# A change to a kernel

A Trainium2 kernel in raw Bass. Each change is traced through the code before it is run; then its result is given, and at the end why.

## The inputs

From the reference program:

~~~python
D_MODEL = 2048
BATCH = 1
SEQ = 256
DEPTH = 2
GRID_W = 64
D_MIX = D_MODEL
N_MIXERS = 4
D_GROUP = D_MIX // N_MIXERS
HEAD_DIM = 64
N_NA_HEADS = D_GROUP // HEAD_DIM
N_RET_HEADS = D_GROUP // HEAD_DIM
N_FFT_GROUPS = 4
FFT_GROUP_DIM = D_GROUP // N_FFT_GROUPS
NA_KH_MAX = 8
NA_KW = 16
RET_CHUNK = 128
CONV_WIDTH = 31
ROPE_BASE = 10000.0
EPS = 1e-6
N_IN_PIECES = 13
D_IN = N_IN_PIECES * D_GROUP
CTX_LEN = 256
N_MIXERS_2 = 2
N_POOL_LAYERS = (DEPTH + N_MIXERS_2 - 1) // N_MIXERS_2
N_MLA_LAYERS = DEPTH // N_MIXERS_2
POOL_WIDTH = D_MODEL
POOL_GROUPS = 4
POOL_GROUP_DIM = POOL_WIDTH // POOL_GROUPS
POOL_WINDOWS = (2, 4, 8, 16)
MLA_HEADS = 16
Q_LORA_RANK = 512
KV_LORA_RANK = 512
QK_NOPE_DIM = 128
QK_ROPE_DIM = 64
V_HEAD_DIM = 128
MLA_WIDTH = MLA_HEADS * V_HEAD_DIM
MLA_IN_WIDTH = Q_LORA_RANK + KV_LORA_RANK + QK_ROPE_DIM + MLA_WIDTH
MLA_SCALE = (QK_NOPE_DIM + QK_ROPE_DIM) ** -0.5
Q_BLOCK = 128
NORM_EPS = 1e-6
_drawn_inputs = setup_inputs
def setup_inputs(seed=0):
    out = dict(first_inputs(seed))
    for name, value in second_inputs(seed + 1).items():
        if name != "x":
            out[name + "_2"] = value
    return out
def setup_inputs(seed=0):
    import zlib
    import numpy as np
    out = dict(_drawn_inputs(seed))
    spreads = {}
    factors = {'norm_g': 8.0,
     'b_ada': 5.537,
     'na_rel_bias': 8.0,
     'conv_b': 8.0,
     'conv_ln_g': 8.0,
     'conv_ln_b': 8.0,
     'final_g': 29.602,
     'ada_b_2': 11.691,
     'pool_b_grp_2': 42.521,
     'mla_q_norm_2': 10.513,
     'post_norm_2': 3.232,
     'pool_scale_2': 4.172,
     'mla_kv_norm_2': 3.258}
    for name, (base, spread) in spreads.items():
        noise = np.random.default_rng([zlib.crc32(name.encode()), seed]).standard_normal(out[name].shape)
        drawn = base * np.exp(spread * noise) if base else spread * noise
        out[name] = __import__('jax').numpy.asarray(drawn.astype(out[name].dtype))
    for name, factor in factors.items():
        out[name] = (out[name] * factor).astype(out[name].dtype)
    return out
~~~

## The kernel

This version passes the check below. Parts that the changes do not touch are left out, as marked.

~~~python
from contextlib import ExitStack
import numpy as np
import concourse.bass as bass
from concourse import mybir
F32 = mybir.dt.float32
F32R = mybir.dt.float32r
ALU = mybir.AluOpType
ACT = mybir.ActivationFunctionType
AX_X = mybir.AxisListType.X
ds = bass.ds
P = 128
D = 2048
KT = D // P
SEQ = 256
TT = SEQ // P
DEPTH = 2
GRP = 512
NCH = GRP // P
HEADS = 8
HD = 64
GRID_W = 64
NA_KW = 16
TAB_R, TAB_C = 15, 31
TAPS = 31
HALO = TAPS // 2
PADDED = SEQ + 2 * HALO
EPS = 1e-6
MASKED = -1.0e30
RING = 4
SLOT_K = 2
BLK = KT // SLOT_K
ADA_W = 1024
ADA_SLOTS = KT
ADA_RING = 3
PIECES = [("na_q", 2, 1), ("na_k", 3, 1), ("na_v", 4, 0), ("ret_q", 6, 1), ("ret_k", 7, 1), ("ret_v", 8, 0),
          ("fft_x", 0, 0), ("cv_a", 10, 1), ("cv_b", 11, 1), ("na_g", 5, 1), ("cv_g", 12, 1), ("fft_g", 1, 1),
          ("ret_g", 9, 1)]
LINKS = 2 * 8 + 8 + 4 + 1
NAMES = [p[0] for p in PIECES]
NP_ = len(PIECES)
NFIN = 5
SMALL_STEP = 2 * NP_
OUT_STEP = SMALL_STEP + 1
STEPS = OUT_STEP + 2 * (D // GRP)
# ... lines 45 to 51 stand in the diff
for name_, n_ in [("c", 16), ("c2", 16), ("cctx", 16), ("norm_g", 32), ("pre", 32), ("b_ada", 192),
                  ("final_g", 16), ("post", 32), ("conv_b", 8), ("ln_g", 8), ("ln_b", 8), ("conv_w", 248),
                  ("b_grp", 16), ("p_scale", 16), ("q_norm", 4), ("kv_norm", 4), ("logit", 32)]:
    COLS[name_] = NCOL
    NCOL += n_
CUR = {}
CURW = 0
for name_, base_, per_, shift_, n_ in [("conv_w", "conv_w", 124, 0, 124), ("conv_b", "conv_b", 4, 0, 4),
                                       ("ln_g", "ln_g", 4, 0, 4), ("ln_b", "ln_b", 4, 0, 4),
                                       ("b_gate", "b_ada", 48, 32, 16), ("b_next", "b_ada", 48, 48, 32),
                                       ("norm_next", "norm_g", 16, 16, 16), ("lgam", None, 16, 0, 16),
                                       ("c_next", None, 16, 0, 16)]:
    CUR[name_] = (CURW, base_, per_, shift_, n_)
    CURW += n_
CTX = 256
ALL = SEQ + CTX
AT = ALL // P
POOL_WINDOWS = (2, 4, 8, 16)
MLA_HEADS = 16
PAIRS = MLA_HEADS // 2
NOPE, ROPE, VD = 128, 64, 128
LORA = 512
UQ_W = 2 * (NOPE + ROPE)
UKV_W = 2 * (NOPE + VD)
MLA_SCALE = float((NOPE + ROPE) ** -0.5)
POOL_STAGES = [s for g in range(4) for s in (("u", g, 8, 6), ("gate", g, 8, 8), ("grp", g, 2, 2))]
POOL_STAGES += [("out", q, 8, 8) for q in range(4)]
MLA_STAGES = [("ckv", 0, 8, 8), ("cq", 0, 8, 8), ("kr", 0, 2, 2), ("g", 0, 8, 8), ("g", 1, 8, 6), ("g", 2, 8, 0),
              ("g", 3, 8, 0)]
POOL0 = DEPTH * SLOTS_A
MLA0 = POOL0 + sum(s[2] for s in POOL_STAGES)
PAIR0 = MLA0 + sum(s[2] for s in MLA_STAGES)
MLA_OUT0 = PAIR0 + 4 * PAIRS
ADA_POOL0 = (4 + 6 * DEPTH) * ADA_SLOTS
ADA_MLA0 = ADA_POOL0 + 6 * ADA_SLOTS
# ... lines 87 to 113 left out
def pack(parts):
# ... lines 115 to 118 left out
    return at, np.ascontiguousarray(np.concatenate(list(parts.values()), 1).astype(np.float32))
# ... lines 120 to 145 left out
def program(nc, x, w_in, w_small, w_out, ada_w, cols_d, rel_d, tab_d, ctx_in, pool_in, pool_grp, pool_out, mla_in,
            mla_uq, mla_ukv, mla_out, pool_tab_d, rope_tab_d, x_save, out):
    TAB, _ = shape_tables()
    TABW = tab_d.shape[1]
    with ExitStack() as ctx:
# ... lines 151 to 157 left out
        ada_raw = sb("ada_raw", [P, ADA_RING, ADA_W])
# ... lines 159 to 174 left out
        nv = sb("nv", [P, TT * GRP], where=phase_a)
        rq = sb("rq", [P, NCH * SEQ], where=phase_a)
        rk = sb("rk", [P, NCH * SEQ], where=phase_a)
        rv = sb("rv", [P, TT * GRP], where=phase_a)
# ... lines 179 to 217 left out
        x2 = xs[:, :].rearrange("p (t n) -> p t n", t=TT)
# ... lines 219 to 265 left out
        ada_landed = [sem(f"ada_landed{r}") for r in range(ADA_RING)]
        ada_used = sem("ada_used")
        ada_cols = sem("ada_cols")
        ada_read = sem("ada_read")
# ... lines 270 to 283 left out
        ft_uv, ft_uv_sb, ft_y, ft_hi, ft_lo = (sem("ft_" + n) for n in ("uv", "uv_sb", "y", "hi", "lo"))
# ... lines 285 to 288 left out
        o_hi, o_lo = sem("o_hi"), sem("o_lo")
        x_back = sem("x_back")
        dg_ok, row_ps, row_ok = sem("dg_ok"), sem("row_ps"), sem("row_ok")
        mod_ok, rot, halo, na_sum, gated, dch_l = (sem(n) for n in ("mod_ok", "rot", "halo", "na_sum", "gated", "dch_l"))
        cur_ok = sem("cur_ok")
        res_ok, x_saved = sem("res_ok"), sem("x_saved")
        fin_n, fin_x, stored = sem("fin_n"), sem("fin_x"), sem("stored")
# ... lines 296 to 311 left out
        def layer_slots():
            for _, piece, _ in PIECES:
                for s in range(BLK):
                    yield "in", piece * GRP, s
# ... lines 316 to 318 left out
            for q in range(D // GRP):
                for s in OUT_ORDER:
                    yield "out", q * GRP, s
        @block.sync
        def _(sp):
# ... lines 324 to 329 left out
            with sp.Fori(0, DEPTH) as l:
                for g, (kind, at, s) in enumerate(layer_slots()):
                    if not (at == 0 and s == 0 and kind != "small"):
                        sp.wait_ge(w_lo, l * SLOTS_A + g + 1)
                    if kind == "in":
                        src = w_in_v[:, ds(l, 1), SLOT_K * s:SLOT_K * s + SLOT_K, at:at + GRP]
                    elif kind == "small":
                        src = small_v[:, ds(l, 1), NCH * at + SLOT_K * s:NCH * at + SLOT_K * s + SLOT_K, :]
                    else:
                        src = out_v[:, ds(l, 1), SLOT_K * s:SLOT_K * s + SLOT_K, at:at + GRP]
# ... lines 340 to 354 left out
            for kind, i, n, _ in POOL_STAGES:
                for s in range(n):
                    k = slice(SLOT_K * s, SLOT_K * s + SLOT_K)
                    at = i * GRP + (D if kind == "gate" else 0)
                    load(g, pgr[i, :, k, :] if kind == "grp" else (pout if kind == "out" else pin)[:, k, at:at + GRP])
                    g += 1
            for kind, i, n, _ in MLA_STAGES:
                for s in range(n):
                    k = slice(SLOT_K * s, SLOT_K * s + SLOT_K)
# ... lines 364 to 369 left out
                    else:
                        at = {"cq": 0, "ckv": LORA, "g": 2 * LORA + ROPE + i * GRP}[kind]
                        load(g, min_[:, k, at:at + GRP])
# ... lines 373 to 383 left out
            for q in range(4):
                for s in range(BLK):
                    load(g, mout[:, SLOT_K * s:SLOT_K * s + SLOT_K, q * GRP:(q + 1) * GRP])
                    g += 1
        @block.gpsimd
        def _(pool):
            pool.memset(ones[:, :], 1.0).then_inc(set_up, 1)
            pool.memset(ada_acc[:, :, :], 0.0).then_inc(w_lo, RING)
            pool.memset(small[:, :], 0.0).then_inc(w_used, RING)
            pool.memset(mod[:, :, :], 0.0).then_inc(ada_used, ADA_RING)
            pool.memset(csil[:, :, :], 0.0).then_inc(set_up, 1)
            pool.wait_ge(w_lo, RING)
            pool.wait_ge(w_used, RING)
            pool.wait_ge(ada_used, ADA_RING)
            pool.memset(ones[:, :], 1.0).then_inc(set_up, 1)
            pool.dma_start(x2, x.rearrange("(t p) n -> p t n", p=P)).then_inc(x_in, 16)
            pool.dma_start(x_save, x).then_inc(stored, 16)
            ada_v = ada_w.rearrange("l (k p) n -> p (l k) n", p=P)
            def ada_load(i, l, piece, k, count):
                pool.wait_ge(ada_used, count + 1)
                pool.dma_start(ada_raw[:, i % ADA_RING, :].unsqueeze(1),
                               ada_v[:, ds(l * KT + k, 1), piece * ADA_W:(piece + 1) * ADA_W]
                               ).then_inc(ada_landed[i % ADA_RING], 16)
            for i in range(4 * ADA_SLOTS):
                ada_load(i, 0, i // ADA_SLOTS, i % ADA_SLOTS, i)
            pool.wait_ge(stored, 16)
            for l in range(DEPTH):
                if l:
                    pool.wait_ge(cv_lo, l)
                for h in range(HEADS):
                    for par in range(2):
                        src = bass.AP(rel_d.tensor,
# ... lines 416 to 433 stand in the diff
            pool.dma_start(save_v, x2).then_inc(stored, 16)
            pool.wait_ge(stored, 32 + 64 * DEPTH)
            pool.wait_ge(row_ok, 4 * DEPTH + 4)
            pool.dma_start(x4[:, 0:TT, :], save_v).then_inc(b_in, 16)
            pool.dma_start(x4[:, TT:AT, :], ctx_v).then_inc(b_in, 16)
            pool.dma_start(ptab[:, :], pool_tab_d).then_inc(b_in, 16)
            pool.dma_start(pid[:, :], rope_tab_d[:, 2 * SEQ + P:2 * SEQ + 2 * P]).then_inc(b_in, 16)
            for i in range(6 * ADA_SLOTS):
                j = i // ADA_SLOTS
                ada_load(ADA_POOL0 + i, *((2, 4 + j) if j < 2 else (3, j - 2)), i % ADA_SLOTS, ADA_POOL0 + i)
            pool.wait_ge(p_sc, 1)
            for q in range(4):
                if q:
                    pool.wait_ge(t_add, 4 * q)
                a = slice(q * GRP, (q + 1) * GRP)
                pool.dma_start(ub[:, 0:TT, :], save_v[:, :, a]).then_inc(t_x, 16)
                pool.dma_start(ub[:, TT:AT, :], ctx_v[:, :, a]).then_inc(t_x, 16)
            pool.wait_ge(t_add, 16)
            pool.dma_start(save_v, x4[:, 0:TT, :]).then_inc(t_save, 16)
            pool.dma_start(rtab[:, :], rope_tab_d).then_inc(t_save, 16)
            for i in range(2 * ADA_SLOTS):
                n = ADA_MLA0 + i
                ada_load(n, 3, 4 + i // ADA_SLOTS, i % ADA_SLOTS, n)
            pool.wait_ge(p_olo, 16)
            pool.dma_start(x4[:, 0:TT, :], save_v).then_inc(x_back, 16)
            pool.wait_ge(t_add, 16 + 8)
            pool.dma_start(out.rearrange("(t p) n -> p t n", p=P), x4[:, 0:TT, :]).then_inc(stored, 16)
            pool.wait_ge(stored, 48 + 64 * DEPTH)
        @block.tensor
        def _(pe):
            def mm3(dst, ah, al, bh, bl, start, stop):
# ... lines 465 to 467 left out
            def slot(g, count, turned, bank0, k0, first, last, act_h, act_l):
                r = g % RING
                pe.wait_ge(w_lo, count + RING + 1)
                for kk in range(SLOT_K):
                    a, z = first and kk == 0, last and kk == SLOT_K - 1
                    k = k0 + kk
                    if turned:
                        for j in range(NCH):
                            w = slice(kk * 512 + j * P, kk * 512 + (j + 1) * P)
                            mm = mm3(ps[:, bank0 + j // 2, (j % 2) * SEQ:(j % 2 + 1) * SEQ], wh[:, r, w], wl[:, r, w],
                                     act_h[:, k, :], act_l[:, k, :], a and j % 2 == 0, z)
                    else:
                        w = slice(kk * 512, (kk + 1) * 512)
                        for t in range(TT):
                            tk = slice(t * P, (t + 1) * P)
                            mm = mm3(ps[:, bank0 + t, :], act_h[:, k, tk], act_l[:, k, tk], wh[:, r, w], wl[:, r, w],
                                     a, z)
                mm.then_inc(w_used, 1)
            def ada_columns(n, bank_=7):
                pe.wait_ge(ada_used, (n + 1) * ADA_SLOTS + ADA_RING)
                if not (isinstance(n, int) and n == 0):
                    pe.wait_ge(ada_read, n)
                for v in range(2):
                    for j in range(8):
                        c = 256 + v * 8 + j
                        mm = pe.matmul(ps[:, bank_, c:c + 1], ada_acc[:, v, j * P:(j + 1) * P], ones[:, 0:1],
                                       start=True, stop=True)
                mm.then_inc(ada_cols, 1)
            pe.wait_ge(set_up, 3)
            pe.wait_ge(consts_in, 32)
            for n in range(4):
                ada_columns(n)
            with pe.Fori(0, DEPTH) as l:
                pe.wait_ge(xn_ok, l + 1)
                for n in range(8):
                    if n == 0:
                        pe.wait_ge(ada_read, l * 6 + 4)
                    for kk in range(2):
                        for t in range(TT):
                            k = 2 * n + kk
# ... lines 508 to 513 stand in the diff
                        pe.wait_ge(na_pt, l * HEADS + h + 1)
                        if h >= 2 and h % 2 == 0:
                            pe.wait_ge(na_out, l * 4 + h // 2)
                        lo = 64 * (h % 2)
                        for kt in range(TT):
                            mm = pe.matmul(ps[lo:lo + 64, 6, 0:SEQ], nv_[:, kt, h * HD:(h + 1) * HD],
                                           ptr[:, h % 2, kt * SEQ:(kt + 1) * SEQ], start=kt == 0, stop=kt == TT - 1)
                        mm.then_inc(na_pv, 1)
                    h = t - NA0 - 1
                    if 0 <= h < HEADS:
                        pe.wait_ge(na_probs, l * HEADS + h + 1)
                        if h:
                            pe.wait_ge(na_pt, l * HEADS + h)
                        for kt in range(TT):
                            for i in range(TT):
                                mm = pe.transpose(ps[:, 5, kt * SEQ + i * P:kt * SEQ + (i + 1) * P],
                                                  sp_[:, h % 2, i * SEQ + kt * P:i * SEQ + (kt + 1) * P], ident)
                        mm.then_inc(na_turned, 1)
                    h = t - NA0
                    if 0 <= h < HEADS:
                        if h == 0:
                            pe.wait_ge(piece_out, l * NP_ + 3)
                        else:
                            pe.wait_ge(na_biased, l * HEADS + h)
                        lo = 64 * (h % 2)
                        q_, k_ = chunks(nq), chunks(nk)
                        for i in range(TT):
                            mm = pe.matmul(ps[:, 4, i * SEQ:(i + 1) * SEQ],
                                           q_[lo:lo + 64, h // 2, i * P:(i + 1) * P],
                                           k_[lo:lo + 64, h // 2, :], start=True, stop=True)
                        mm.then_inc(na_scores, 1)
                    h = t - RET0 - 2
                    if 0 <= h < HEADS and h % 2:
                        pe.wait_ge(rt_sq, l * 4 + h // 2 + 1)
                        if h > 1:
                            pe.wait_ge(rt_var, l * 4 + h // 2)
                        pe.matmul(ps[:, 5, 0:SEQ], tb("head_mean"), sq_t, start=True, stop=True).then_inc(rt_ssq, 1)
                    h = t - RET0 - 1
                    if 0 <= h < HEADS:
                        pe.wait_ge(rt_p, l * HEADS + h + 1)
                        if h >= 2 and h % 2 == 0:
                            pe.wait_ge(rt_out, l * 4 + h // 2)
                        if h == 0:
                            pe.wait_ge(na_out, l * 4 + 4)
                        lo = 64 * (h % 2)
                        for kt in range(TT):
                            mm = pe.matmul(ps[lo:lo + 64, 6, 0:SEQ], rv_[:, kt, h * HD:(h + 1) * HD],
                                           rp[:, h % 2, kt * SEQ:(kt + 1) * SEQ], start=kt == 0, stop=kt == TT - 1)
                        mm.then_inc(rt_pv, 1)
                    h = t - RET0
                    if 0 <= h < HEADS:
                        if h == 0:
                            pe.wait_ge(piece_fin, l * NFIN + 2)
                            pe.wait_ge(piece_out, l * NP_ + 6)
                        else:
                            pe.wait_ge(rt_p, l * HEADS + h)
                        lo = 64 * (h % 2)
                        q_, k_ = chunks(rq), chunks(rk)
                        for j in range(TT):
                            mm = pe.matmul(ps[:, 4, j * SEQ:(j + 1) * SEQ],
# ... lines 574 to 592 stand in the diff
                                           start=kt == 0, stop=kt == TT - 1)
# ... lines 594 to 608 stand in the diff
                    if t == LN0 + 1:
                        pe.wait_ge(cv_sq, l + 1)
                        for c in range(NCH):
                            mm = pe.matmul(ps[:, 7, 0:SEQ], ones[:, :], chunks(gt)[:, c, :], start=c == 0,
                                           stop=c == NCH - 1)
                        mm.then_inc(cv_var, 1)
                for t in range(2 * NP_):
                    mixers(t)
                    p, turned = t // 2, PIECES[t // 2][2]
                    if t % 2 == 0:
                        if p == 0:
                            pe.wait_ge(ht_ok, l * 8 + 4)
                        if p >= 2:
                            pe.wait_ge(piece_out, l * NP_ + p - 1)
                    for i in range(RING):
                        g = t * RING + i
                        s = g % BLK
                        if p == 0:
                            pe.wait_ge(h_lo, l * 8 + s + 1)
                        slot(g, l * SLOTS_A + g, turned, 2 * (p % 2), SLOT_K * s, s == 0, s == BLK - 1, hh, hl)
                mixers(SMALL_STEP)
                pe.wait_ge(piece_out, l * NP_ + 12)
                for i in range(RING):
                    g = SMALL_STEP * RING + i
                    m, s = i // 2, i % 2
                    if i == 0:
                        pe.wait_ge(ft_lo, l * NCH + NCH)
                    if i == 2:
                        pe.wait_ge(cv_lo, l + 1)
                        pe.wait_ge(rt_var, l * 4 + 4)
                        pe.wait_ge(rt_p, l * 8 + 8)
                    slot(g, l * SLOTS_A + g, True, 2 + 2 * m, SLOT_K * s, s == 0, s == 1,
                         chunks(sh if m else yh), chunks(sl if m else yl))
                for q in range(4):
# ... lines 643 to 648 stand in the diff
                    elif q == 1:
                        pe.wait_ge(small_mul, l * 2 + 1)
                    else:
                        pe.wait_ge(res_ok, l * 4 + q - 1)
# ... lines 653 to 658 stand in the diff
            pe.wait_ge(fin_n, 1)
            for q in range(4):
                pe.wait_ge(dg_ok, 4 * DEPTH + q + 1)
                pe.wait_ge(row_ok, 4 * DEPTH + q)
                pe.matmul(ps[:, 7, :], ones[:, :], diag, start=True, stop=True).then_inc(row_ps, 1)
            def turn_x(n):
                pe.wait_ge(b_xn, n + 1)
                for k in range(KT):
                    if k >= 8:
                        pe.wait_ge(b_ht, n * KT + k - 7)
                    for t in range(AT):
                        mm = pe.transpose(ps[:, k % 8, t * P:(t + 1) * P], x4[:, t, k * P:(k + 1) * P],
                                          idm if n else pid[:, :])
                    mm.then_inc(b_T, 1)
            def slot_T(g, bank0, k0, first, last, ah, al, n, chunks_=NCH, per=1):
                r = g % RING
                pe.wait_ge(w_lo, g + RING + 1)
                for kk in range(SLOT_K):
                    a, z = first and kk == 0, last and kk == SLOT_K - 1
                    for j in range(chunks_):
                        w = slice(kk * 512 + j * P, kk * 512 + (j + 1) * P)
                        b, c = bank0 + j // per, (j % per) * n
                        mm = mm3(ps[:, b, c:c + n], wh[:, r, w], wl[:, r, w], ah[:, k0 + kk, 0:n], al[:, k0 + kk, 0:n],
                                 a and j % per == 0, z)
                mm.then_inc(w_used, 1)
            def slot_N(g, bank0, k0, first, last, ah, al, tiles_):
                r = g % RING
                pe.wait_ge(w_lo, g + RING + 1)
                for kk in range(SLOT_K):
                    w = slice(kk * 512, (kk + 1) * 512)
                    for t in range(tiles_):
                        tk = slice(t * P, (t + 1) * P)
# ... lines 691 to 695 left out
            for kind, i, n, _ in POOL_STAGES:
                if kind == "u" and i == 0:
                    pe.wait_ge(b_ht, KT - 4)
                elif kind == "u":
                    ada_columns(15 + i, 0)
                    pe.wait_ge(ada_read, 16 + i)
# ... lines 702 to 717 left out
                elif i == 0:
                    ada_columns(19, 0)
                    pe.wait_ge(ada_read, 20)
                elif i == 1:
                    pe.wait_ge(p_grp, 16)
                else:
                    pe.wait_ge(p_y, i - 1)
                    if i == 2:
                        ada_columns(20, 0)
                        pe.wait_ge(ada_read, 21)
# ... lines 728 to 744 left out
            ada_columns(21, 0)
# ... lines 746 to 755 left out
            for kind, i, n, _ in MLA_STAGES:
# ... lines 757 to 760 left out
                elif kind == "kr":
                    ada_columns(22)
                    pe.wait_ge(ada_read, 23)
# ... lines 764 to 777 left out
                elif i == 2:
                    pe.wait_ge(m_n, 3)
                    ada_columns(23)
# ... lines 781 to 783 left out
                for s in range(n):
# ... lines 785 to 788 left out
                    elif kind == "kr":
                        r = g % RING
                        pe.wait_ge(w_lo, g + RING + 1)
                        for kk in range(8):
                            w = slice(kk * P, (kk + 1) * P)
# ... lines 794 to 800 left out
            def proj_q(p, r0):
                for s in range(2):
                    r = (r0 + s) % RING
                    pe.wait_ge(w_lo, p * 4 + (PAIR0 + s + RING + 1))
                    for kk in range(SLOT_K):
                        a, z = s == 0 and kk == 0, s == 1 and kk == 1
                        k = 2 * s + kk
                        for j in range(3):
                            w = slice(kk * UQ_W + j * P, kk * UQ_W + (j + 1) * P)
# ... lines 810 to 813 left out
            def proj_kv(p, r0, s):
# ... lines 815 to 817 left out
                for kk in range(SLOT_K):
# ... lines 819 to 823 left out
                    for t in range(AT):
                        tk = slice(t * P, (t + 1) * P)
# ... lines 826 to 882 left out
            pe.wait_ge(ada_read, 24)
# ... lines 884 to 909 left out
        def _(act):
# ... lines 911 to 932 left out
            with act.Fori(0, DEPTH) as l:
                base = l * SLOTS_A
                act.wait_ge(ada_read, l * 6 + 4)
                for t in range(TT):
                    act.activation(bank(4 * t, 4), x2[:, t, :], ACT.Square,
# ... lines 938 to 940 left out
                act.wait_ge(stored, l * 64 + 16)
                act.activation(x2[:, 0, :], x2[:, 0, :], ACT.Copy, scale=small[:, 44:45])
                act.activation(x2[:, 1, :], x2[:, 1, :], ACT.Copy, scale=small[:, 45:46]).then_inc(xn_ok, 1)
# ... lines 944 to 983 left out
                def mixers(t):
# ... lines 985 to 1013 left out
                    g = (t - FFT0) // 2
                    if 0 <= g < NCH and (t - FFT0) % 2 == 0:
# ... lines 1016 to 1031 left out
                for t in range(STEPS):
                    his(t, base, l * STEPS)
                    if 2 <= t <= SMALL_STEP and t % 2 == 0:
                        pieces_out(t)
                    mixers(t)
# ... lines 1037 to 1045 left out
                    if t >= OUT_STEP and (t - OUT_STEP) % 2 == 0:
                        q = (t - OUT_STEP) // 2
                        act.wait_ge(row_ps, l * 4 + q + 1)
                        if q:
                            act.wait_ge(res_ok, l * 4 + q)
                        act.activation(row, ps[:, 7, :], ACT.Copy).then_inc(row_ok, 1)
                act.wait_ge(res_ok, l * 4 + 4)
            for t in range(TT):
                act.activation(bank(4 * t, 4), x2[:, t, :], ACT.Square,
# ... lines 1055 to 1057 left out
            act.wait_ge(stored, 64 * DEPTH + 16)
            act.activation(x2[:, 0, :], x2[:, 0, :], ACT.Copy, scale=small[:, 44:45])
            act.activation(x2[:, 1, :], x2[:, 1, :], ACT.Copy, scale=small[:, 45:46]).then_inc(fin_n, 1)
            for q in range(4):
# ... lines 1062 to 1064 left out
                act.activation(row, ps[:, 7, :], ACT.Copy).then_inc(row_ok, 1)
# ... lines 1066 to 1095 left out
            act.wait_ge(row_ok, 4 * DEPTH + 4)
            norm_tokens(0)
            def pool_extras(kind, i):
# ... lines 1099 to 1114 left out
                elif kind == "out":
                    q = i - 1
                    act.wait_ge(p_olo, 8)
                    y_out(q, bank4(4 * (q % 2), 4), x4[:, :, q * GRP:(q + 1) * GRP], 24, q, AT)
# ... lines 1119 to 1223 left out
            def mla_out_extras(q):
# ... lines 1225 to 1230 left out
                else:
                    y_out(4 + q - 1, bank4(4 + 2 * ((q - 1) % 2), 2), ym[:, :, (q - 1) * GRP:q * GRP], 40, q - 1, TT)
# ... lines 1233 to 1246 left out
        def _(dve):
# ... lines 1248 to 1262 left out
            def ada_result(n, kind, half, bias, norm, bank_=7):
# ... lines 1264 to 1267 left out
                ins.then_inc(ada_read, 1)
                if kind == 1:
                    dve.wait_ge(ada_read, n + 1)
# ... lines 1271 to 1286 left out
            for n in range(4):
# ... lines 1288 to 1290 left out
                for k in range(ADA_SLOTS):
                    i = n * ADA_SLOTS + k
                    if k:
                        dve.wait_ge(ada_used, i + ADA_RING)
                    ada_slot(i, i % ADA_RING, 16 * (i // ADA_RING + 1), k, 1, csil[:, 0, :])
            ada_result(3, 1, 1, cl("b_ada", 24, 8), cl("norm_g", 8, 8))
            def residual(l, q):
                dve.wait_ge(w_used, l * SLOTS_A + (OUT_STEP + 2 * q + 2) * RING + RING)
                dve.wait_ge(row_ok, l * 4 + q + 1)
                if q == 0:
                    dve.wait_ge(x_back, l * 16 + 16)
                y = bank(2 * (q % 2), 2).rearrange("p (t n) -> p t n", t=TT)
                g_ = gt[:, :].rearrange("p (t n) -> p t n", t=TT)
                if q:
                    dve.wait_ge(res_ok, l * 4 + q)
                dve.tensor_tensor(g_, y, bc(row, TT), ALU.mult).then_inc(gated, 1)
                dve.wait_ge(gated, l * 4 + q + 1)
                m = x2[:, :, q * GRP:(q + 1) * GRP]
                dve.tensor_tensor(m, m, g_, ALU.add).then_inc(res_ok, 1)
# ... lines 1310 to 1323 left out
            with dve.Fori(0, DEPTH) as l:
# ... lines 1325 to 1363 left out
                        rotate(rq, 0)
                    elif name == "ret_k":
                        rotate(rk, 1)
                    elif name == "cv_b":
                        m = u[:, :, HALO:HALO + SEQ]
                        dve.tensor_tensor(m, m, chunks(gt), ALU.mult).then_inc(piece_fin, 1)
                    elif name == "na_g":
                        dve.wait_ge(na_out, l * 4 + 4)
                        m = o[:, 4:8, :]
                        dve.tensor_tensor(m, m, chunks(gt), ALU.mult).then_inc(piece_fin, 1)
                    elif name == "ret_g":
                        dve.wait_ge(rt_done, l * 4 + 4)
                        m = o[:, 8:12, :]
                        dve.tensor_tensor(m, m, chunks(gt), ALU.mult).then_inc(piece_fin, 1)
                    elif name == "cv_a":
                        dve.wait_ge(na_biased, l * HEADS + HEADS)
                        dve.memset(u[:, :, 0:HALO], 0.0)
                        dve.memset(u[:, :, HALO + SEQ:PADDED], 0.0).then_inc(halo, 1)
                def convolve(first, last):
                    for i in range(first, last):
                        tap, c = i // NCH, i % NCH
                        w_ = cu("conv_w", c * TAPS + tap)
                        if i == 0:
                            dve.wait_ge(halo, l + 1)
                            dve.wait_ge(piece_fin, l * NFIN + 3)
                        if tap == 0:
                            b_ = cu("conv_b", c)
                            ins = dve.tensor_scalar(yc[:, c, :], u[:, c, 0:SEQ], w_, b_, ALU.mult, ALU.add)
                        else:
                            dve.wait_ge(cv_tap, l * (TAPS * NCH) + i - NCH + 1)
                            ins = dve.scalar_tensor_tensor(yc[:, c, :], u[:, c, tap:tap + SEQ], w_, yc[:, c, :],
# ... lines 1395 to 1402 stand in the diff
                        else:
                            kind, half = (j - 2) // 2, j % 2
                            ada_result(n, kind, half,
                                       cu("b_next", 16 * kind + 8 * half, 8), cu("norm_next", 8 * half, 8))
                    h = t - NA0
                    if 0 <= h < HEADS:
                        if h == 0:
                            dve.wait_ge(slab_in, l * 256 + 256)
                        sl_ = slab_v[:, h, :, ::-1]
                        link_l(dve.tensor_tensor(bm[:, :].rearrange("p (e c) -> p e c", e=6), sl_,
                                                 bc(tb("mask"), 6), ALU.add))
                        dve.wait_ge(na_scores, l * HEADS + h + 1)
                        if h >= 2:
                            dve.wait_ge(na_turned, l * HEADS + h - 1)
                        for i in range(TT):
                            e = (2 - 2 * i) * GRID_W
                            dve.tensor_tensor(sp_[:, h % 2, i * SEQ:(i + 1) * SEQ], ps[:, 4, i * SEQ:(i + 1) * SEQ],
                                              bm[:, e:e + SEQ], ALU.add).then_inc(na_sum, 1)
                        dve.wait_ge(na_sum, l * 2 * HEADS + 2 * h + 2)
                        dve.tensor_reduce(small[:, 46:48], tiles(sp_[:, h % 2, :]), AX_X, ALU.max,
                                          negate=True).then_inc(na_biased, 1)
                    h = t - RET0
                    if 0 <= h < HEADS:
                        f_, b_ = cu("lgam", h), cu("lgam", HEADS + h)
                        link_l(dve.tensor_scalar(dec[:, :], tb("lag_f"), f_, None, ALU.mult))
                        dve.scalar_tensor_tensor(dec[:, :], tb("lag_b"), b_, dec[:, :], ALU.mult,
                                                 ALU.add).then_inc(rt_lag, 1)
                    h = t - RET0 - 1
                    if 0 <= h < HEADS and h % 2:
                        dve.wait_ge(rt_pv, l * HEADS + h + 1)
                        dve.tensor_copy(o[:, 8 + h // 2, :], ps[:, 6, 0:SEQ]).then_inc(rt_out, 1)
# ... lines 1434 to 1437 left out
                    if t == LN0:
                        dve.wait_ge(cv_mean, l + 1)
                        dve.scalar_tensor_tensor(yc, bc(ps[:, 7, 0:SEQ], NCH), -1.0 / GRP, yc, ALU.mult,
                                                 ALU.add).then_inc(cv_d, 1)
                    if t == LN0 + 1:
                        dve.wait_ge(cv_var, l + 1)
                        dve.tensor_scalar(ln_t, ps[:, 7, 0:SEQ], 1.0 / GRP, EPS, ALU.mult, ALU.add).then_inc(cv_v, 1)
                def mixers_last(t):
# ... lines 1446 to 1458 left out
                            dve.wait_ge(rt_pv, l * HEADS + h - 1)
                        dve.tensor_tensor(rp[:, h % 2, :], ps[:, 4, :], dec[:, :], ALU.mult).then_inc(rt_p, 1)
                    h = t - RET0 - 2
                    if 0 <= h < HEADS and h % 2:
                        dve.wait_ge(rt_std, l * 4 + h // 2 + 1)
                        link_l(dve.reciprocal(norm_t, norm_t))
                        m = o[:, 8 + h // 2, :]
                        dve.tensor_tensor(m, m, norm_t, ALU.mult).then_inc(rt_done, 1)
                    g = (t - FFT0) // 2
                    if 0 <= g < NCH and (t - FFT0) % 2:
                        dve.wait_ge(ft_hi, l * NCH + g + 1)
                        a = slice(g * SEQ, (g + 1) * SEQ)
                        dve.tensor_tensor(yl[:, a], ps[:, 7, 0:SEQ], yh[:, a].bitcast(F32),
                                          ALU.subtract).then_inc(ft_lo, 1)
                    if t == LN0 + 1:
                        dve.wait_ge(cv_std, l + 1)
                        link_l(dve.reciprocal(ln_t, ln_t))
                        dve.tensor_tensor(yc, yc, bc(ln_t, NCH), ALU.mult).then_inc(cv_n, 1)
                        dve.wait_ge(cv_hi, l + 1)
                        dve.tensor_tensor(sl[:, :], yc.rearrange("p c t -> p (c t)"), sh[:, :].bitcast(F32),
                                          ALU.subtract).then_inc(cv_lo, 1)
                def ada_in_layer(i):
                    j, k = i // ADA_SLOTS, i % ADA_SLOTS
                    n = 4 * ADA_SLOTS + i
                    if k:
                        dve.wait_ge(ada_used, l * (6 * ADA_SLOTS) + n + ADA_RING)
                    ada_slot(None, n % ADA_RING, l * (16 * 6 * ADA_SLOTS // ADA_RING) + 16 * (n // ADA_RING + 1), k,
                             1 if j < 2 else 2, csil[:, 0, :] if j < 2 else cu("c_next", 0, 16))
                linked = [0]
                def link_l(ins):
                    linked[0] += 1
# ... lines 1490 to 1506 stand in the diff
                        convolve((t - CONV0) * n, min((t - CONV0 + 1) * n, TAPS * NCH))
                        if t == LN0 - 1:
                            dve.wait_ge(cv_tap, l * (TAPS * NCH) + TAPS * NCH)
                            dve.tensor_copy(small[:, 52:53], small[:, 44:45]).then_inc(cv_y, 1)
                    if t == OUT_STEP:
                        for m in range(2):
                            dst = o[:, 12 * m:12 * m + 4, :]
                            dve.tensor_tensor(dst, bank(2 + 2 * m, 2).rearrange("p (c t) -> p c t", c=NCH), dst,
                                              ALU.mult).then_inc(small_mul, 1)
                    if t in (SMALL_STEP, OUT_STEP):
                        for i in range(4):
                            n = (t - SMALL_STEP) * 4 + i
                            k = SLOT_K * OUT_ORDER[n]
                            dve.wait_ge(o_hi, l * 8 + n + 1)
                            dve.tensor_tensor(hl[:, k:k + 2, :], o[:, k:k + 2, :], hh[:, k:k + 2, :].bitcast(F32),
                                              ALU.subtract).then_inc(o_lo, 1)
                    if t >= SMALL_STEP and t % 2 == 0 and t < STEPS:
                        q = (t - SMALL_STEP) // 2
                        if q:
                            dve.wait_ge(row_ps, l * 4 + q)
                        if q < 4:
                            diag_row(None, mod[:, 0, 32 + 4 * q:36 + 4 * q])
                    if t > OUT_STEP and (t - OUT_STEP) % 2 == 0:
                        residual(l, (t - OUT_STEP) // 2 - 1)
                residual(l, 3)
                assert linked[0] == LINKS, linked
            rstd_of_x(DEPTH)
            for q in range(4):
                if q:
                    dve.wait_ge(row_ps, 4 * DEPTH + q)
                diag_row(None, cl("final_g", 4 * q, 4))
                if q == 0:
                    dve.wait_ge(fin_n, 1)
                dve.wait_ge(row_ok, 4 * DEPTH + q + 1)
                m = x2[:, :, q * GRP:(q + 1) * GRP]
# ... lines 1542 to 1547 left out
            def h_of(n):
# ... lines 1549 to 1554 left out
                for k in range(KT + 1):
                    if k < KT:
# ... lines 1557 to 1559 left out
                        for v in range(2):
                            a = slice(v * SEQ, (v + 1) * SEQ)
# ... lines 1562 to 1568 left out
            def ada_more(n, vecs):
                if n % ADA_SLOTS:
                    dve.wait_ge(ada_used, n + ADA_RING)
                ada_slot(n, n % ADA_RING, 16 * (n // ADA_RING + 1), n % ADA_SLOTS, vecs, csil[:, 1, :])
# ... lines 1573 to 1622 left out
            def y_norm(n, tiles_, t0):
# ... lines 1624 to 1629 left out
                dve.wait_ge(ada_read, 22 if n == 0 else 24)
                dve.tensor_tensor(m, m, bc(cl("post", 16 * n, 16), 2), ALU.mult).then_inc(t_gp, 1)
                dve.wait_ge(t_gp, n + 1)
            def tail(n, q, v_count, dg, ident_, row_, y, add, width, off):
# ... lines 1634 to 1644 left out
                c = slice(q * GRP, (q + 1) * GRP)
# ... lines 1646 to 1651 left out
                elif q == 0:
                    dve.wait_ge(x_back, 16 * DEPTH + 16)
# ... lines 1654 to 1780 left out
def kernel(**inputs):
# ... lines 1782 to 1792 left out
    assert cols.shape[1] == NCOL
# ... lines 1794 to 1816 left out
    args.append(nc.dram_tensor("x_save", (SEQ, D), F32, kind="Internal").ap())
# ... lines 1818 to 1821 left out
~~~

## The check

Each version is built for the chip and then run in the instruction-level simulator with its race detector on. The run must end, and the outputs must be finite and agree with the reference within bounds. A version can fail by a data race, a semaphore race, a deadlock, NaN or inf, wrong values, a read of memory that it has not written, or a refusal by the build. The simulator fills memory that was never written with NaN and refuses most reads of bytes that still belong to an earlier tile. The race detector takes semaphore waits and drains, with what follows from them, as order. Queue order serves between TensorE's matmuls and transposes, except in the row-tile case below; on another engine it does not order a compute instruction's write after an earlier compute instruction's read, whatever the distance. It also counts as data races, when nothing orders them, two engines on one PSUM bank and 32-partition quadrant, reads included; two matmuls from different row tiles of one tiling mode into one bank and quadrant; and two Pool instructions in which different Q7 cores both read or both write the same 16 partitions, the cores being counted from each operand's start partition. A wait on an engine's compute instruction covers its earlier compute instructions. Most reads of SBUF or PSUM bytes last written under another tensor's name are refused, padding included.

## Change 1, to the kernel above

~~~diff
--- before.py
+++ after.py
@@ -45,7 +45,11 @@
 SLOTS_A = STEPS * RING
 NA0, RET0, FFT0, CONV0, LN0 = 7, 16, 15, 18, 24
 CONV_STEPS = LN0 - CONV0
-ADA_STEPS = 24
+ADA_AT = [4] * 8 + [3, 3, 3, 3, 2, 2] + [3, 3, 2, 2, 2, 2, 2] + [2, 2, 2, 2, 2, 3, 3] + [3, 3, 3, 3, 2, 2] + [0]
+ADA_FIRST = [sum(ADA_AT[:t]) for t in range(len(ADA_AT))]
+ADA_END = [t for t in range(1, STEPS) if ADA_FIRST[t] % ADA_SLOTS == 0 and ADA_FIRST[t] > ADA_FIRST[t - 1]]
+X_OUT_AT = [ADA_FIRST[OUT_STEP + 4] + 2, ADA_FIRST[OUT_STEP + 6] + 2]
+assert len(ADA_AT) == STEPS and sum(ADA_AT) == 6 * ADA_SLOTS and len(ADA_END) == 6
 OUT_ORDER = [2, 3, 4, 5, 0, 1, 6, 7]
 COLS = {}
 NCOL = 0
@@ -416,18 +420,24 @@
                                       ((l * HEADS + h) * TAB_R + (5 - par)) * TAB_C + 15 - (GRID_W - 1),
                                       [[1, GRID_W], [TAB_C, 6], [1, GRID_W]])
                         pool.dma_start(slab_v[par * GRID_W:(par + 1) * GRID_W, h], src).then_inc(slab_in, 16)
-                for i in range(ADA_STEPS * 4):
+                save_t = x_save.rearrange("(t p) n -> p t n", p=P)
+                def x_out(q):
+                    pool.wait_ge(res_ok, l * 4 + q + 1)
+                    a = slice(q * GRP, (q + 1) * GRP)
+                    pool.dma_start(save_t[:, :, a], x2[:, :, a]).then_inc(stored, 16)
+                for i in range(6 * ADA_SLOTS):
+                    if i == ADA_FIRST[OUT_STEP + 1] + ADA_RING:
+                        pool.wait_ge(o_lo, l * 8 + 8)
+                        pool.wait_ge(stored, 16 + 64 * l)
+                        pool.dma_start(x2, save_t).then_inc(x_back, 16)
+                    elif i in X_OUT_AT:
+                        x_out(X_OUT_AT.index(i))
                     j = i // ADA_SLOTS
                     lay, piece = (l, 4 + j) if j < 2 else (l + 1, j - 2)
                     n = 4 * ADA_SLOTS + l * 6 * ADA_SLOTS + i
                     ada_load(n, lay, piece, i % ADA_SLOTS, n)
-                pool.wait_ge(o_lo, l * 8 + 8)
-                pool.wait_ge(stored, 16 + 64 * l)
-                pool.dma_start(x2, x_save.rearrange("(t p) n -> p t n", p=P)).then_inc(x_back, 16)
-                for q in range(4):
-                    pool.wait_ge(res_ok, l * 4 + q + 1)
-                    pool.dma_start(x_save.rearrange("(t p) n -> p t n", p=P)[:, :, q * GRP:(q + 1) * GRP],
-                                   x2[:, :, q * GRP:(q + 1) * GRP]).then_inc(stored, 16)
+                for q in range(len(X_OUT_AT), 4):
+                    x_out(q)
             pool.wait_ge(fin_x, 4)
             pool.wait_ge(stored, 16 + 64 * DEPTH)
             save_v, ctx_v = (a.rearrange("(t p) n -> p t n", p=P) for a in (x_save, ctx_in))
@@ -508,6 +518,7 @@
                             mm = pe.transpose(ps[:, n, kk * SEQ + t * P:kk * SEQ + (t + 1) * P],
                                               x2[:, t, k * P:(k + 1) * P], ident)
                     mm.then_inc(xT_ps, 1)
+                ada_made = [4]
                 def mixers(t):
                     h = t - NA0 - 2
                     if 0 <= h < HEADS:
@@ -574,19 +585,23 @@
                                            k_[lo:lo + 64, h // 2, j * P:(j + 1) * P],
                                            q_[lo:lo + 64, h // 2, :], start=True, stop=True)
                         mm.then_inc(rt_scores, 1)
-                    if t % 4 == 0 and 4 <= t <= ADA_STEPS:
+                    if t in ADA_END:
                         g = (t - FFT0) // 2
-                        if 0 <= g < NCH:
+                        if t >= OUT_STEP:
+                            pe.wait_ge(row_ok, l * 4 + (t - OUT_STEP) // 2 + 1)
+                        elif 0 <= g < NCH and (t - FFT0) % 2:
                             pe.wait_ge(ft_uv_sb, l * NCH + g + 1)
-                        elif g >= NCH:
-                            pe.wait_ge(ft_lo, l * NCH + NCH)
-                        ada_columns(l * 6 + t // 4 + 3)
+                        elif 0 < g <= NCH:
+                            pe.wait_ge(ft_lo, l * NCH + g)
+                        ada_columns(l * 6 + ADA_END.index(t) + 4)
+                        ada_made[0] = ADA_END.index(t) + 5
                     g = (t - FFT0) // 2
                     if 0 <= g < NCH and (t - FFT0) % 2 == 0:
                         if g == 0:
                             pe.wait_ge(piece_out, l * NP_ + 7)
                         else:
                             pe.wait_ge(ft_lo, l * NCH + g)
+                        pe.wait_ge(ada_read, l * 6 + ada_made[0])
                         dft = tb("dft_t").rearrange("p (k n) -> p k n", k=TT)
                         for kt in range(TT):
                             mm = pe.matmul(ps[:, 7, :], fx[:, kt, g * P:(g + 1) * P], dft[:, kt, :],
@@ -594,15 +609,14 @@
                         mm.then_inc(ft_uv, 1)
                     elif 0 <= g < NCH:
                         pe.wait_ge(ft_uv_sb, l * NCH + g + 1)
-                        if t % 4 == 0:
-                            pe.wait_ge(ada_read, l * 6 + t // 4 + 4)
+                        pe.wait_ge(ada_read, l * 6 + ada_made[0])
                         c = tb("dft_c")
                         pe.matmul(ps[:, 7, 0:SEQ], c[:, 0:P], uv[:, g % 2, 0:SEQ], start=True, stop=False)
                         pe.matmul(ps[:, 7, 0:SEQ], c[:, P:2 * P], uv[:, g % 2, SEQ:2 * SEQ], start=False,
                                   stop=True).then_inc(ft_y, 1)
                     if t == LN0:
                         pe.wait_ge(cv_y, l + 1)
-                        pe.wait_ge(ada_read, l * 6 + 10)
+                        pe.wait_ge(ada_read, l * 6 + ada_made[0])
                         for c in range(NCH):
                             mm = pe.matmul(ps[:, 7, 0:SEQ], ones[:, :], yc[:, c, :], start=c == 0, stop=c == NCH - 1)
                         mm.then_inc(cv_mean, 1)
@@ -643,6 +657,7 @@
                     pe.wait_ge(dg_ok, l * 4 + q + 1)
                     if q:
                         pe.wait_ge(row_ok, l * 4 + q)
+                    pe.wait_ge(ada_read, l * 6 + ada_made[0])
                     pe.matmul(ps[:, 7, :], ones[:, :], diag, start=True, stop=True).then_inc(row_ps, 1)
                     if q == 0:
                         pe.wait_ge(piece_out, l * NP_ + 13)
@@ -653,6 +668,8 @@
                     for i in range(BLK):
                         g = (OUT_STEP + 2 * q) * RING + i
                         s = OUT_ORDER[i]
+                        if i == RING and OUT_STEP + 2 * q + 1 in ADA_END:
+                            mixers(OUT_STEP + 2 * q + 1)
                         if q == 0:
                             pe.wait_ge(o_lo, l * 8 + i + 1)
                         slot(g, l * SLOTS_A + g, False, 2 * (q % 2), SLOT_K * s, i == 0, i == BLK - 1, hh, hl)
@@ -1395,8 +1412,8 @@
                                                            ALU.mult, ALU.add)
                         ins.then_inc(cv_tap, 1)
                 def mixers_first(t):
-                    if t % 4 == 0 and 4 <= t <= ADA_STEPS:
-                        j = t // 4 - 1
+                    if t in ADA_END:
+                        j = ADA_END.index(t)
                         n = l * 6 + (4 + j)
                         if j < 2:
                             ada_result(n, 2, j, cu("b_gate", 8 * j, 8), None)
@@ -1490,17 +1507,17 @@
                     ins.then_inc(dch_l, 1)
                     dve.wait_ge(dch_l, l * LINKS + linked[0])
                 for t in range(STEPS):
-                    ada_now = t < ADA_STEPS
+                    ada_now = list(range(ADA_FIRST[t], ADA_FIRST[t] + ADA_AT[t]))
                     for i in range(RING):
                         lo(t, i, base)
-                        if ada_now and t % 4:
-                            ada_in_layer(4 * t + i)
+                        if i < len(ada_now) and t not in ADA_END:
+                            ada_in_layer(ada_now[i])
                     if 2 <= t <= SMALL_STEP and t % 2 == 0:
                         pieces_fin(t)
                     mixers_first(t)
-                    if ada_now and t % 4 == 0:
-                        for i in range(RING):
-                            ada_in_layer(4 * t + i)
+                    if t in ADA_END:
+                        for i in ada_now:
+                            ada_in_layer(i)
                     mixers_last(t)
                     if CONV0 <= t < LN0:
                         n = -(-TAPS * NCH // CONV_STEPS)
~~~

### Trace

1. The diff, in order.
 - Constants: `ADA_STEPS` goes; `ADA_AT`, `ADA_FIRST`, `ADA_END`, `X_OUT_AT` and an assert come in.
 - Pool: the reload of x2 (`x_back`) and the x_save stores (`stored`, waits on `res_ok`) move into the `ada_load` loop, placed by `i`; a tail loop issues the remaining quarters.
 - PE: `ada_made` is added; `ada_columns` runs at `t in ADA_END` with new guards (`row_ok`, `ft_uv_sb`, `ft_lo`) on PSUM bank 7; bank 7 users wait on `ada_read` at `ada_made[0]`; `mixers` is also called inside the out projection at `i == RING`.
 - DVE: `ada_result` runs at `t in ADA_END`; slots are taken from `ada_now`.

2. The constants by hand. `PIECES` has 13 entries, so SMALL_STEP = 26, OUT_STEP = 27, STEPS = 27 + 2·4 = 35. `ADA_AT` has 8 + 6 + 7 + 7 + 6 + 1 = 35 entries. Its groups sum to 32, 16, 16, 16, 16, 0, which is 96 = 6·16.
 ADA_FIRST: t=4: 16, t=8: 32, t=14: 48, t=21: 64, t=27: 77, t=28: 80, t=29: 83, t=30: 86, t=31: 89, t=32: 92, t=33: 94, t=34: 96.
 ADA_END = [4, 8, 14, 21, 28, 34], six entries, so the assert holds.

3. `X_OUT_AT = [ADA_FIRST[OUT_STEP + 4] + 2, ADA_FIRST[OUT_STEP + 6] + 2]`. The first is ADA_FIRST[31] + 2 = 91. The second is ADA_FIRST[33] + 2 = 94 + 2 = 96.
 Can `i` reach 96? The loop is `for i in range(6 * ADA_SLOTS)`, so i runs from 0 to 95. The value 91 matches and gives `x_out(0)`. The value 96 never matches, so `x_out(1)` is not issued in the loop.

4. Does the tail catch q=1? `for q in range(len(X_OUT_AT), 4)` is range(2, 4): q = 2 and 3 only. So each layer issues three stores (q = 0, 2, 3), and columns 512 to 1023 of x2 are never stored. The assert does not look at `X_OUT_AT`.

5. What the missing store does to `stored`. The start gives 16 from `pool.dma_start(x_save, x)`. Layer 0 then adds 3·16 = 48, for 64 in all. In layer 1, ACT has `act.wait_ge(stored, l * 64 + 16)`, which is 80, before it scales x2 and raises `xn_ok`. Pool has `pool.wait_ge(stored, 16 + 64 * l)`, also 80, at i = 83.
 Does another increment of `stored` come in time? The printed ones are the initial one, `x_out`, the `save_v` store after the layers, and the output store. The `save_v` store follows the Pool loop, which cannot pass its own wait on 80. No printed line supplies the missing 16, so ACT and Pool in layer 1 wait for ever, and PE stops at `pe.wait_ge(xn_ok, l + 1)` with l = 1.

6. Does layer 0 fail before that? The Pool order first. The reload sits at i = 77's successor ADA_FIRST[28] + 3 = 83. `ada_load(82)` needs `ada_used` 83, that is, slots up to 79 consumed, which DVE does at t = 27. `o_lo` 8 comes from DVE at t = 26 and 27. DVE takes slot 83 at t = 29 ahead of `residual(0, 0)`, which waits on `x_back`; the reload waits for nothing DVE does after that point.
 `x_out(0)` at i = 91 waits for `res_ok` 1, raised at DVE t = 29. Slot 91 is taken at t = 31. No cycle there.

7. PE in the out steps of layer 0. q = 0 calls `mixers(28)` after four slots. That runs only the ADA branch: h values lie past 8, g = 6, and t is neither 24 nor 25. It waits `row_ok` 0 + (28−27)//2 + 1 = 1, so ACT has read bank 7. `ada_columns(8)` needs `ada_used` 9·16 + 3, covering slots 0 to 79 of the layer; the last is DVE's at t = 27.
 q = 3 calls `mixers(34)`, waiting `row_ok` 4, and needs slots through 95, taken at t = 33. ACT's row copy for q = 3 waits `res_ok` 3, raised by `residual(0, 2)` at t = 33. All of these can be met.

8. Bank 7 elsewhere. At t = 14, g = −1, and the FFT has not begun. At t = 21, g = 3 and (21−15)%2 = 0, so the guard is `ft_lo` at 3, after DVE's read of the previous group; the next matmul waits `ada_read` at `ada_made[0]` = 8. LN0 at 24 waits for the same value. Row matmuls for q = 1 to 3 wait `ada_read` 9, after DVE's columns of t = 28. At t = 34, `ada_columns(9)` follows the row read. Writers and readers of the bank are ordered by these waits.

9. DVE's slots per step are at most 4, so `i < len(ada_now)` within RING takes them all; at ADA_END steps the second loop does. Order matches the Pool's i order. The bodies of `ada_slot` and part of `ada_result` are left out, as is the refresh of `cu`, so nothing is claimed about those.

10. Weighing. The skipped `x_out(1)` is certain on every schedule: `stored` reaches 64 where layer 1 demands 80. No race was found in the printed lines of layer 0. Wrong values from the stale quarter of x_save would need a run that gets past the wait. The forecast is a hang as layer 1 begins.

Verdict before the run: it deadlocks (chance of passing: 2 in 100).

### Result

The version deadlocked.

~~~text
DeadlockException: Deadlock detected!
simulate(): machine quiescent with 9 timeline(s) still parked — deadlock:
  Core 0: PE waits for ACT, ACT waits for PL, PL waits for DVE, DVE waits for PE.
  The program has branches, so an instruction said to be still to come may never run.
  Core 0: PE is stuck at I-18078 (FusedRegOps, just before kernel.py:518): xn_ok (Sem124) is 1 and must be >= 2. ACT I-11633 (Activation, kernel.py:960) adds 1 on each pass of its loop, and ACT is stuck in that loop at I-11632.
  Core 0: ACT is stuck at I-11632 (Activation, kernel.py:959): stored (Sem186) is 64 and must be >= 80. PL I-2154 (DMACopy, kernel.py:427) would add 16, but comes 90 instructions after I-1975, where PL is stuck; 4 more instructions would add to it.
  Core 0: PL is stuck at I-1975 (DMACopy, kernel.py:408): ada_used (Sem110) is 163 and must be >= 164. DVE I-14123 (TensorScalarPtr, kernel.py:1275) adds 1 on each pass of its loop, and DVE is stuck in that loop at I-14053; 223 more instructions would add to it.
  Core 0: DVE is stuck at I-14053 (TensorScalarPtr, kernel.py:1359): xT_ps (Sem125) is 8 and must be >= 9. PE I-2545 (Matmult, kernel.py:518) adds 1 on each pass of its loop, and PE is stuck in that loop at I-18078; 7 more instructions would add to it.
  Core 0: SP is stuck at I-17
~~~

## Trying a fix

Steps 3 to 5 found this fault. ACT's `stored` of 64 against 80 is the missing `x_out(1)`; PE's `xn_ok`, DVE's `xT_ps` and Pool's `ada_used` of 163 against 164 follow. The second entry of `X_OUT_AT` must be below 96; 95 keeps the store in the loop.

~~~diff
--- before.py
+++ after.py
@@ -49,5 +49,5 @@
 ADA_FIRST = [sum(ADA_AT[:t]) for t in range(len(ADA_AT))]
 ADA_END = [t for t in range(1, STEPS) if ADA_FIRST[t] % ADA_SLOTS == 0 and ADA_FIRST[t] > ADA_FIRST[t - 1]]
-X_OUT_AT = [ADA_FIRST[OUT_STEP + 4] + 2, ADA_FIRST[OUT_STEP + 6] + 2]
+X_OUT_AT = [ADA_FIRST[OUT_STEP + 4] + 2, ADA_FIRST[OUT_STEP + 6] + 1]
 assert len(ADA_AT) == STEPS and sum(ADA_AT) == 6 * ADA_SLOTS and len(ADA_END) == 6
 OUT_ORDER = [2, 3, 4, 5, 0, 1, 6, 7]
~~~

The loop now issues quarters 0 and 1 at 91 and 95, the tail quarters 2 and 3, so `stored` gains 64 per layer. At 95 Pool waits for `res_ok` 2, which DVE raises at t = 31, before it needs slot 95 at t = 33, so no cycle arises. Layer 0 ran without a reported race. The remaining risk is a fault in layer 1 or the later stages that the deadlock hid. Chance of passing: 90 in 100.

The patched version passed the check.

The run passed in the simulator, with the patched version not run on a chip, so the count and the missing quarter are both mended. It bears out the forecast but not "must be below 96": a tail starting at 1 would also issue `x_out(1)`. The patch cures the fault and gives up no part of the change; that store stays in the loop. The assert still does not look at `X_OUT_AT`.

## Why change 1 failed

The rule is the code's own semaphore arithmetic: each pass over a layer has to add 4·16 = 64 to `stored`, because `act.wait_ge(stored, l * 64 + 16)` counts four stores per layer. Before the change, `for q in range(4):` after the loop gave every quarter its store, whatever the index did.

A chip would hang too: the Trainium skill's page on debugging hangs names unsatisfiable semaphore waits as a cause (not run).

The trace in hindsight. The forecast was right. Steps 3 to 5 decided it.

Step 6 is false in "`ada_load(82)` needs `ada_used` 83": in layer 0 the count is 64 + 82 = 146, so the wait is for 147. Its conclusion, slots up to 79 consumed at t = 27, is right.

Step 5 names Pool's wait on 80 as what holds it; the message has Pool held sooner, at `ada_used` 164. ACT's part is as forecast. The first run shows that layer 0 runs through. Step 9 left the hidden bodies of `ada_slot` and `ada_result` open; the pass of the patched version bears on them only in the simulator.

To carry over. When work is spread over a loop by matching the index against a computed list, evaluate every entry against the loop's range. Then recount the semaphore total that the next pass of the outer loop demands.
